# A change to a kernel

A Trainium2 kernel in raw Bass. Each change is traced through the code before it is run; then its result is given, and at the end why.

## The inputs

From the reference program:

~~~python
D_MODEL = 1024
BATCH = 1
SEQ = 256
DEPTH = 2
GRID_W = 64
CTX_LEN = 256
HEAD_DIM = 64
EPS = 1e-6
NEG = -1e30
FOURIER_WIDTH = D_MODEL // 2
FOURIER_GROUPS = 4
FOURIER_GROUP_CH = FOURIER_WIDTH // FOURIER_GROUPS
WIN_Q_HEADS = (D_MODEL // 2) // HEAD_DIM
WIN_KV_HEADS = 2
WIN_RADIUS = 128
WIN_BLOCK = 128
EV_IN_WIDTH = FOURIER_WIDTH + (WIN_Q_HEADS + 2 * WIN_KV_HEADS) * HEAD_DIM
EV_OUT_WIDTH = FOURIER_WIDTH + WIN_Q_HEADS * HEAD_DIM
NA_HEADS = D_MODEL // HEAD_DIM
NA_KH = 8
NA_KW = 16
ROPE_THETA = 10000.0
ROPE_FREQS = HEAD_DIM // 4
D_FF = ((8 * D_MODEL // 3 + 255) // 256) * 256
N_EVEN = (DEPTH + 1) // 2
N_ODD = DEPTH // 2
DEPTH_2 = 1
N_META = 16
D_HY = 512
HY_GROUPS = 8
HY_SHORT = 3
HY_EMB = 33
HY_BANDS = (HY_EMB - 1) // 2
HY_FFN = 64
HY_TARGET = 1e-2
HY_DECAY_HI = 0.3
HY_DECAY_LO = 1.5
D_RG = 1024
RG_HEADS = 8
RG_HEAD_DIM = D_RG // RG_HEADS
RG_CONV = 4
RG_C = 8.0
PEER_HEADS = 8
N_KEYS = 128
N_EXPERTS = N_KEYS * N_KEYS
D_KEY = 256
def setup_inputs(seed=0):
    out = dict(first_inputs(seed))
    for name, value in second_inputs(seed + 1).items():
        if name != "x":
            out[name + "_2"] = value
    return out
def setup_inputs(seed=0):
    import zlib
    import numpy as np
    out = dict(_drawn_inputs(seed))
    spreads = {}
    factors = {'norm1_g': 5.924,
     'norm2_g': 3.662,
     'ev_q_norm': 8.0,
     'ev_k_norm': 8.0,
     'ev_sink': 8.0,
     'od_q_norm': 8.0,
     'od_k_norm': 8.0,
     'od_rel_bias': 8.0,
     'g_final_2': 24.985,
     'b_gate_2': 54.832,
     'hy_freq_2': 37.477,
     'rg_gate_b_2': 200.0,
     'g_ffn_2': 200.0,
     'meta_2': 8.0,
     'g_mix_2': 8.0,
     'hy_conv_b_2': 8.0,
     'hy_w1_2': 2.699,
     'hy_b1_2': 2.699,
     'hy_w2_2': 2.814,
     'hy_b2_2': 3.702,
     'hy_w3_2': 2.704,
     'hy_b3_2': 3.581,
     'rg_conv_b_2': 64.0,
     'rg_gate_w_2': 18.192,
     'rg_lambda_2': 60.672}
    for name, (base, spread) in spreads.items():
        noise = np.random.default_rng([zlib.crc32(name.encode()), seed]).standard_normal(out[name].shape)
        drawn = base * np.exp(spread * noise) if base else spread * noise
        out[name] = __import__('jax').numpy.asarray(drawn.astype(out[name].dtype))
    for name, factor in factors.items():
        out[name] = (out[name] * factor).astype(out[name].dtype)
    return out
~~~

## The kernel

This version passes the check below. Parts that the changes do not touch are left out, as marked.

~~~python
from contextlib import ExitStack
import numpy as np
import concourse.bass as bass
from concourse import mybir
F32 = mybir.dt.float32
F32R = mybir.dt.float32r
U32 = mybir.dt.uint32
ALU = mybir.AluOpType
ACT = mybir.ActivationFunctionType
AX = mybir.AxisListType.X
P = 128
D = 1024
DC = D // P
L = 256
C = 256
T = L + C
QT = L // P
FF = 2816
FC = FF // P
HD = 64
EPS = 1e-6
NEG = -1e30
META = 16
LT = META + L
HY = 512
HC = HY // P
RC = 8
EMB = 33
HF = 64
FQ = 384
TTW = [128, 128, LT - 256]
KEYS = 128
# ... lines 33 to 38 stand in the diff
RING = 6
PARTS = 3
LB = 3
LOWEST = -3.0e38
OWN1 = 3
OWNP = 5
CONDW = 42
GROUP = 2
STREAM = [("ada0a", 16), ("ev_in", 10), ("ada0b", 32), ("ada1a", 16), ("ev_out", 8), ("ffn_gu0", 2 * FC), ("ffn_d0", FC),
          ("od_in", 24), ("ada1b", 32), ("od_out", 8), ("ffn_gu1", 2 * FC), ("ffn_d1", FC),
          ("w_in2a", 16), ("rg_gate0", 2), ("w_in2b", 12), ("w_in2c", 6), ("rg_gate1", 2), ("w_in2d", 10), ("rg_out", 8),
          ("hy_out", 4), ("w_out2", 8), ("wq", 16), ("peer0", AHEAD), ("peerx", EXTRA),
          ("peer", 2 * KEYS - DONE)]
SLOT = {}
_at = 0
for _n, _c in STREAM:
    SLOT[_n] = _at
    _at += _c
NSLOTS = _at
SPLIT = ("ev_in", "ev_out", "ffn_gu0", "ffn_d0", "od_in", "ffn_gu1", "ffn_d1", "w_in2a", "w_in2b", "w_in2c", "w_in2d",
         "wq", "peer0", "peer")
ORD = {}
KIND = []
_n = [0, 0]
for _name, _c in STREAM:
    _k = _name in SPLIT
    ORD[_name] = _n[_k]
    for _i in range(_c):
        KIND.append((_k, _n[_k], _name, _i))
        _n[_k] += 1
HALF = RING // 2
_base = SLOT["peerx"]
KEEP = [(_base + HALF + _i) % RING for _i in range(HALF)]
# ... lines 72 to 81 stand in the diff
    LAST.append(_held[_r][-1] if _r in _held else None)
    _held.setdefault(_r, []).append(_s)
    LOADS.append(len(_held[_r]))
TILES = [("ev_in", 10), ("ev_out", 8), ("ffn_gu0", 2 * FC), ("ffn_d0", 8), ("od_in", 16), ("od_out", 8),
         ("ffn_gu1", 2 * FC), ("ffn_d1", 8), ("w_in2a", 16), ("rg_gate0", 16), ("w_in2b", 12),
         ("w_in2c", 6), ("rg_gate1", 16), ("w_in2d", 10), ("rg_out", 8), ("hy_out", 8), ("w_out2", 8), ("wq", 16), ("peer0", AHEAD)]
TILE = {}
_at = 0
for _n, _c in TILES:
    TILE[_n] = _at
    _at += _c
PARAMS = [("c", 16), ("ada_b", 96), ("n1g", 16), ("n2g", 16), ("gmix", 8), ("gffn", 8), ("qkg", 4),
          ("sink", 8), ("hcw", 36), ("hcb", 12), ("hskip", 4), ("rcw", 64), ("rcb", 16), ("rgb", 32),
          ("rlam", 16), ("bgate", 16), ("hyb", 4)]
MIX = [(_n, _j) for _n in ("w_in2a", "w_in2b", "w_in2c", "w_in2d") for _j in range(dict(TILES)[_n])]
PAR = {}
_at = 0
for _n, _c in PARAMS:
    PAR[_n] = _at
    _at += _c
NPAR = _at
X0 = 0
H0 = 4096
P0 = 12288
SQ0 = 20480
# ... lines 107 to 124 left out
XC0, RG0, IG0, TG0, HFW0 = (14144 + 2176 * _i for _i in range(5))
# ... lines 126 to 172 left out
def extra_until(q):
    return 0 if q < 0 else min(EXTRA * DC, DC + (EXTRA - 1) * DC * (q + 1) // EXTRA_HALVES)
# ... lines 175 to 180 left out
ROUNDS = (KEYS - 2 - DONE) // 3
def up_block(e):
    return 2 * (e - 1) - DONE
def spread_block(e):
    return min(2 * e + 3, KEYS + e) - DONE
def build(nc, t, out):
    with ExitStack() as ctx:
        small_zone = ctx.enter_context(nc.sbuf_tensor("small_zone", [P, NSMALL], F32))
        ring = ctx.enter_context(nc.sbuf_tensor("weight_ring", [P, RING * 1024], F32))
# ... lines 190 to 221 left out
        w_parts = ctx.enter_context(nc.sbuf_tensor("w_parts", [P, PARTS * 2 * 1024], F32R))
# ... lines 223 to 234 left out
        wp = [w_parts[:, r * 2048:(r + 1) * 2048].rearrange("p (h n) -> p h n", h=2) for r in range(PARTS)]
        ap_ = a_parts[:, :].rearrange("p (r h n) -> p r h n", r=3, h=2)
        twins = [ctx.enter_context(nc.psum_tensor(f"banks{2 * i}", [P, 1024], F32)) for i in range(4)]
        bank = [twins[i // 2][:, i % 2 * 512:(i % 2 + 1) * 512] for i in range(8)]
# ... lines 239 to 259 left out
        kept = [ring[:, r * 1024 + j * L:r * 1024 + (j + 1) * L] for r in KEEP for j in range(1024 // L)]
# ... lines 261 to 265 left out
        landed = [sem(f"weights_landed{r}") for r in range(RING)]
# ... lines 267 to 366 left out
        gate_psum = sem("expert_gates_summed")
        gate_copied = sem("expert_gates_copied")
        extra_ready = sem("extra_expert_products_ready")
        extra_gelu = sem("extra_expert_gelu_ready")
        extra_gated = sem("extra_expert_activations_gated")
        fin_hi = sem("input_high_parts")
        seeded = sem("residual_in_sum")
# ... lines 374 to 377 left out
        gate_kept = sem("later_gates_copied")
# ... lines 379 to 387 left out
        ea_ready = sem("expert_activations_ready")
        ev_used = sem("expert_activations_used")
# ... lines 390 to 431 left out
        mask_e = view(MASKE0, QT, T)
        bias = [[view(BIAS0 + (2 * qt + g) * 8 * L, 8, L) for g in range(2)] for qt in range(QT)]
        mask_o = view(MASKO0, QT, L)
        stat = view(ST0, 4, 2 * UNITS)
        QKN = [5, 16]
        CHUNKS = [[(4 + j, T, j // 4, SQ0 + j * T, R0 + j * T) for j in range(5)],
                  [(j, [L, T][j // 8], 2 + j // 8, SQ10 + j % 2 * T, R10 + j % 2 * T) for j in range(16)]]
        def keys_of(l, qt):
            return T if l == 1 or qt < QT else C
        def pairs(l):
            return [(pair, qt) for pair in range(ATT[l]["pairs"]) for qt in range(ATT[l]["qt"])]
        def head(half):
            return slice(64 * half, 64 * half + 64)
        def evacuated(eng, name, count):
            eng.wait_ge(tile_free, TILE[name] + count)
        VBANKS = [[3, 6, 7, 2], [0, 1, 3, 6]]
        def down_blocks(m):
            return min(FC, (FC * (m + 1) - 1) // 8 + 3)
        block = ctx.enter_context(nc.Block())
        @block.sync
        def _(sp):
            def load(s):
                sp.dma_start(slot(s), t["stream"][s, :, :]).then_inc(landed[PLACE[s]], 16)
            for s in range(RING):
                load(s)
# ... lines 457 to 464 stand in the diff
                    return extra_ready, i + 1
                if name in ("ada0a", "ada1a") and KIND[last + 1][0]:
                    return ada_rows, 1 + (name == "ada1a")
                if KIND[last + 1][0]:
                    return tile_free, TILE[name] + dict(TILES)[name]
                return blocks_used, n + 2
            s = RING
            while s < NSLOTS:
                sem_, v = release(s)
                run = 1
                while (s + run < NSLOTS and release(s + run) == (sem_, v + run)
                       and PLACE[s + run] == (PLACE[s] + run) % RING and LAST[s + run] == s + run - RING):
                    run += 1
                if run < 2 * RING or LAST[s] != s - RING:
                    sp.wait_ge(sem_, v)
                    load(s)
                    s += 1
                    continue
                with sp.Fori(0, run // RING) as i:
                    for j in range(RING):
                        sp.wait_ge(sem_, i * RING + (v + j))
                        src = t["stream"][bass.ds(i * RING + (s + j), 1), :, :].rearrange("a p n -> p (a n)")
                        sp.dma_start(slot(s + j), src).then_inc(landed[PLACE[s + j]], 16)
                s += run // RING * RING
# ... lines 489 to 493 left out
        def _(pe):
            def weights(s, i=None):
                v = 16 * LOADS[s]
                pe.wait_ge(landed[PLACE[s]], v if i is None else i * 16 + v)
                return slot(s).rearrange("p (k m) -> p k m", k=8)
            def bank_of(n, i=None):
                if n >= LB:
                    pe.wait_ge(tile_free, n - LB + 1 if i is None else i * RING + (n - LB + 1))
                return bank[n % LB]
            def project(name, count, rhs, w, start=0, until=None, normed_by=None):
                s0, n0 = SLOT[name], TILE[name]
                def tile(j, i=None):
                    wb = weights(s0 + j, i)
                    o = bank_of(n0 + j, i)
                    for k in range(DC):
                        if j == 0 and normed_by is not None:
# ... lines 510 to 518 left out
                rounds = count // RING
                if rounds >= 2:
                    with pe.Fori(0, rounds) as i:
                        for j in range(RING):
                            tile(j, i)
                    rest = range(rounds * RING, count)
# ... lines 525 to 528 left out
            def packed(name, tiles, chunks, rhs, w):
                for m in range(tiles):
                    o = bank_of(TILE[name] + m)
                    for k in range(chunks):
                        b = m * chunks + k
                        if b % 8 == 0:
                            wb = weights(SLOT[name] + b // 8)
# ... lines 536 to 539 left out
            def ada(phase, name, b, row, first, last):
                wb = weights(SLOT[name] + b).rearrange("p k m -> p (k m)")
# ... lines 542 to 586 left out
            def project_and_sum(name, rhs, w, k, phase=None):
                for m in range(DC):
                    project(name, DC, rhs, w, m, m + 1)
                    if m == 0 and phase is not None:
# ... lines 591 to 717 left out
            def split_block(n, i=None, parts=None):
                pe.wait_ge(w_lo, n + 1 if i is None else i * RING + (n + 1))
                return (fwp if parts is None else parts)[n % PARTS].rearrange("p h (k m) -> p h k m", k=DC)
            def split_tile(name, j, w, i=None, k_norm=None):
                wb = split_block(ORD[name] + j, i)
                o = bank_of(TILE[name] + j, i)
                for k in range(DC):
                    if k_norm is not None:
# ... lines 726 to 745 left out
            def gate_up(l, w):
                name = f"ffn_gu{l}"
                rounds = 2 * FC // RING
                split_first(name, w, 2 * l + 1)
                for j in range(2, RING):
                    split_tile(name, j, w)
                with pe.Fori(1, rounds) as i:
                    for j in range(RING):
                        split_tile(name, j, w, i)
                for j in range(rounds * RING, 2 * FC):
# ... lines 756 to 830 left out
            def rg_gates(d):
                pe.wait_ge(xc_ready, d + 1)
                name = f"rg_gate{d}"
                for m in range(16):
                    o = bank_of(TILE[name] + m)
                    if m % 8 == 0:
                        wb = weights(SLOT[name] + m // 8)
# ... lines 838 to 975 left out
            for e in range(AHEAD):
                query_tile("peer0", e)
            evacuated(pe, "peer0", AHEAD)
# ... lines 979 to 981 left out
                    mm = pe.transpose(bank[n][:, tt * P:(tt + 1) * P], view(at, QT, P)[:, tt, :], ident)
                mm.then_inc(picks_t, 1)
            pe.wait_ge(picks_copied, 3)
            one1, one2 = view(OH10, 16, P), second_rows[:, :].rearrange("p (j n) -> p j n", j=16)
            def extra_step(n):
                x, k = divmod(n, DC)
                wb = weights(SLOT["peerx"] + x) if k == 0 else slot(SLOT["peerx"] + x).rearrange("p (k m) -> p k m", k=8)
                if k == 0 and x >= 2:
                    pe.wait_ge(extra_gelu, x - 1)
                mm = pe.matmul(bank[5 + x % 2][:, 0:L], wb[:, k, :], N2[:, k, :], start=(k == 0), stop=(k == DC - 1))
                if k == DC - 1:
                    mm.then_inc(extra_ready, 1)
            def gate_tokens(q):
                h = q % 2
                pe.wait_ge(oh1, (q + 1) * OWN1)
                pe.wait_ge(oh2, q + 1)
                if q >= 2:
                    pe.wait_ge(gate_copied, q - 1)
                for j in range(8):
                    if j == OWN1:
                        pe.wait_ge(oh1_act, q + 1)
                    if j == OWNP:
                        pe.wait_ge(oh1_pool, q + 1)
                    mm = pe.matmul(twins[h][:, j * P:(j + 1) * P], one1[:, 8 * h + j, :], one2[:, 8 * h + j, :],
# ... lines 1006 to 1023 stand in the diff
                pe.wait_ge(w_lo, B + b + 1 if i is None else i * RING + (B + b + 1))
                w = wp[(B + b) % PARTS].rearrange("p h (k m) -> p h k m", k=DC)
                o = bank[e % 3]
                def high_product(k):
                    return pe.matmul(o[:, :], w[:, 0, k, :], n2p[:, :, k, :], start=(k == 0), stop=(k == DC - 1))
                def low_product(k):
                    return pe.matmul(o[:, 0:L], w[:, 1, k, :], n2p[:, 0, k, :], start=False, stop=False)
                high_product(0).then_inc(parts_begun, 1)
                low_product(0)
                for k in range(1, DC):
                    low_product(k)
                    mm = high_product(k)
                mm.then_inc(eu_ready, 1)
            def spread(e, b, i=None, last=False):
                pe.wait_ge(ea_ready, e + 1 if i is None else i * 3 + (e + 1))
                pe.wait_ge(w_lo, B + b + 1 if i is None else i * RING + (B + b + 1))
                for n in range(4):
                    for m, (ha, hw) in enumerate(TERMS):
                        mm = pe.matmul(acc[n][:, :], ap_[:, e % 3, ha, (n // 2) * P:(n // 2 + 1) * P],
                                       wp[(B + b) % PARTS][:, hw, (n % 2) * 512:(n % 2 + 1) * 512], start=False,
                                       stop=(last and m == 2), skip_group_check=True)
                        if n == 0 and m == 0:
                            mm.then_inc(parts_begun, 1)
                    if last:
                        mm.then_inc(acc_ready, 1)
                if not last:
# ... lines 1050 to 1055 stand in the diff
                up(e + 2, up_block(e + 2))
                spread(e, spread_block(e))
            with pe.Fori(1, ROUNDS) as i:
                for e in range(DONE, DONE + 3):
                    up(e + 2, up_block(e + 2), i)
                    spread(e, spread_block(e), i)
            for e in range(DONE + 3 * ROUNDS, KEYS):
                if e + 2 < KEYS:
                    up(e + 2, up_block(e + 2))
                spread(e, spread_block(e), last=(e == KEYS - 1))
        @block.scalar
        def _(act):
            links = [0]
            def link(ins):
                links[0] += 1
                ins.then_inc(act_chain, 1)
                act.wait_ge(act_chain, links[0])
            def square(k, c):
                if c == DC - 1:
                    act.activation(stat[:, 3, 0:1], ones[:, 0:1], ACT.Sqrt)
                evacuated(act, BEFORE[k], c + 1)
                if k == 4:
                    act.activation(norms[4]["sq"][:, c, META:LT], HR[:, c, META:LT] if c >= 3 else X[:, c, 0:L],
                                   ACT.Square).then_inc(squares_ready, 1)
                    return
# ... lines 1081 to 1086 left out
            def norm(k):
# ... lines 1088 to 1094 left out
                if k == 2:
                    high("od_in", PARTS - 1, begun=False)
                if k == 4:
                    high_mix(1)
                if k == 0:
                    ada_copy(0)
                    for b in range(PARTS - 1):
                        high("ev_in", b)
# ... lines 1103 to 1120 left out
            def project_in(l, name, j, first):
                if l == 0 and j == 0:
                    high(name, PARTS - 1)
# ... lines 1124 to 1131 left out
                if j + PARTS < dict(STREAM)[name]:
                    high(name, j + PARTS)
# ... lines 1134 to 1150 left out
            def attention(l):
                u0 = l * PAIRS
                us = pairs(l)
                for i in range(PAIRS + 2):
                    if l == 0 and i == PAIRS:
                        for b in range(PARTS - 1):
                            high("ev_out", b, None, owp)
# ... lines 1158 to 1173 left out
            def high(name, b, i=None, parts=None, begun=True):
                s, n = SLOT[name] + b, ORD[name] + b
                v = 16 * LOADS[s]
                act.wait_ge(landed[PLACE[s]], v if i is None else i * 16 + v)
                if n >= PARTS and begun:
                    act.wait_ge(parts_begun, n - PARTS + 2 if i is None else i * RING + (n - PARTS + 2))
                parts = fwp if parts is None else parts
                act.activation(parts[n % PARTS][:, 0, :], slot(s), ACT.Copy).then_inc(w_hi, 1)
            def high_mix(b):
                high(*MIX[b], None, mwp)
            def ffn(l, w):
                name = f"ffn_gu{l}"
                for m in range(FC):
# ... lines 1187 to 1190 left out
                    for b in (2 * m + 3, 2 * m + 4):
                        if b < 2 * FC:
                            high(name, b)
                        else:
                            high(f"ffn_d{l}", b - 2 * FC)
                done = PARTS
                for m in range(DC):
                    until = down_blocks(m)
                    for b in range(done, until):
                        high(f"ffn_d{l}", b)
                    done = until
                    if l == 0:
                        if m == DC - 1:
                            for b in range(PARTS - 1):
                                high("od_in", b)
# ... lines 1206 to 1213 left out
            def before_ffn(l):
                for c in range(DC):
                    if l == 0 and c + PARTS - 1 < DC:
                        high("ev_out", c + PARTS - 1, None, owp)
                    if c == DC - 1:
                        for b in range(PARTS - 1):
                            high(f"ffn_gu{l}", b)
                        high(f"ffn_gu{l}", PARTS - 1, begun=False)
# ... lines 1222 to 1255 left out
            for j in range(14, 16):
                high("od_in", j + 5)
                qk_root(1, j)
            high("od_in", 21)
            v_rows_out(0)
            for b in (22, 23):
                high("od_in", b)
# ... lines 1263 to 1348 left out
            for c in range(DC):
                if c == DC - 1:
                    for b in range(PARTS - 1):
                        high("wq", b, None, query_parts["wq"])
                square(5, c)
            norm(5)
            high("wq", PARTS - 1, None, query_parts["wq"])
# ... lines 1356 to 1363 left out
            for j in range(16):
# ... lines 1365 to 1368 left out
                if j < 15:
                    high(name, b, None, query_parts[name])
# ... lines 1371 to 1373 left out
            high("peer0", PARTS - 1, None, query_parts["peer0"])
            gates = view(0, KEYS, L)
            for e in range(AHEAD):
                if e == AHEAD - 2:
# ... lines 1378 to 1381 left out
                act.activation(gates[:, e, :], b[:, 0:L], ACT.Gelu_apprx_tanh).then_inc(tile_free, 1)
                if e + PARTS < AHEAD:
                    high("peer0", e + PARTS, None, query_parts["peer0"])
# ... lines 1385 to 1387 left out
            act.wait_ge(picks_copied, 3)
            for src, at in ((E1T0, NE1T0), (GT0, NGT0)):
                act.activation(view(at, L), view(src, L), ACT.Copy, scale=-1.0).then_inc(negated, 1)
            act.wait_ge(negated, 2)
            one1 = view(OH10, 16, P)
            later = view(AHEAD * L, L, KEYS - AHEAD)
            gt, ne1, ngt = view(GT0, L), view(NE1T0, L), view(NGT0, L)
            def first_rows(q):
                if q >= 2:
                    act.wait_ge(gate_psum, q - 1)
                rows = one1[:, 8 * (q % 2) + OWN1:8 * (q % 2) + OWNP, :]
                for m in range(OWNP - OWN1):
                    j = 8 * q + OWN1 + m
                    last = act.activation(rows[:, m, :], iota, ACT.Square, bias=ne1[:, j:j + 1])
                last.then_inc(key_distance, 1)
                act.wait_ge(key_distance, q + 1)
                for m in range(OWNP - OWN1):
                    j = 8 * q + OWN1 + m
                    last = act.activation(rows[:, m, :], rows[:, m, :], ACT.Relu, bias=gt[:, j:j + 1], scale=ngt[:, j:j + 1])
                last.then_inc(oh1_act, 1)
            def gates_out(q):
                act.wait_ge(gate_psum, q + 1)
                act.activation(later[:, 8 * q:8 * q + 8, :],
                               twins[q % 2][:, :].rearrange("p (t e) -> p t e", t=8)[:, :, AHEAD:], ACT.Copy).then_inc(gate_kept, 1)
            def extra(x):
                act.wait_ge(extra_ready, x + 1)
                act.activation(kept[x], bank[5 + x % 2][:, 0:L], ACT.Gelu_apprx_tanh).then_inc(extra_gelu, 1)
            act.wait_ge(w_lo, ORD["peer0"] + AHEAD)
            for q in range(L // 8 + 2):
                if q >= 2:
                    gates_out(q - 2)
                if q < L // 8:
                    first_rows(q)
                for x in range(EXTRA):
                    if extra_until(q - 3) < (x + 1) * DC <= extra_until(q - 2):
                        extra(x)
            act.wait_ge(gate_copied, L // 8)
            s0 = SLOT["peer"]
            def copy_half(e, i=None):
                n = e + 1 - DONE
                act.wait_ge(eu_ready, n if i is None else i * 3 + n)
                act.activation(view(HALF0 + e % 3 * L, L), bank[e % 3][:, L:2 * L], ACT.Copy).then_inc(half_copied, 1)
            def gelu(e, i=None):
                n = e + 1 - DONE
# ... lines 1432 to 1438 stand in the diff
            gelu(DONE)
            for e in range(DONE, DONE + 3):
                high("peer", up_block(e + 2), None, wp)
                copy_half(e + 1)
                high("peer", spread_block(e), None, wp)
                gelu(e + 1)
            with act.Fori(1, ROUNDS) as i:
                for e in range(DONE, DONE + 3):
                    high("peer", up_block(e + 2), i, wp)
                    copy_half(e + 1, i)
                    high("peer", spread_block(e), i, wp)
                    gelu(e + 1, i)
            for e in range(DONE + 3 * ROUNDS, KEYS):
                if e + 2 < KEYS:
                    high("peer", up_block(e + 2), None, wp)
                if e + 1 < KEYS:
                    copy_half(e + 1)
                high("peer", spread_block(e), None, wp)
                if e + 1 < KEYS:
                    gelu(e + 1)
            act.activation(stat[:, 3, 0:1], ones[:, 0:1], ACT.Sqrt)
            def final_root(tt):
                act.wait_ge(yvar_ready, tt + 1)
                act.activation(stat[:, 1, tt:tt + 1], stat[:, 1, tt:tt + 1], ACT.Sqrt, bias=small("eps"),
                               scale=1.0 / D).then_inc(ystd_ready, 1)
            for n in range(4):
# ... lines 1465 to 1469 left out
        def _(dve):
# ... lines 1471 to 1475 left out
            def ts(o, a, s1, s2, op0, op1=None):
                if op1 is None:
# ... lines 1478 to 1658 left out
            def low(name, b, i=None, parts=None):
                s, n = SLOT[name] + b, ORD[name] + b
                dve.wait_ge(w_hi, n + 1 if i is None else i * RING + (n + 1))
                parts = fwp if parts is None else parts
# ... lines 1663 to 1969 left out
                    dve.tensor_copy(pair_rows(CHF, tt, g), pair_rows(CH, tt, g))
                    last = dve.tensor_copy(pair_rows(CLF, tt, g), pair_rows(CL, tt, g))
                link(last)
                for half, (rank, dst) in enumerate(((CHF0, E1F0), (CLF0, E2F0))):
                    span = slice(2 * g * TOPK, 2 * (g + 1) * TOPK)
                    link(tt_(EQ, view(rank, QT, P)[:, :, span].unsqueeze(3).broadcast_to([P, QT, 2 * TOPK, TOPK]),
                             ranks.unsqueeze(1).unsqueeze(1).broadcast_to([P, QT, 2 * TOPK, TOPK]), ALU.is_equal))
                    for tt in range(QT):
                        e = EQ[:, tt].rearrange("p (j n) k -> p j n k", j=2)
                        key = TIh[:, tt * PH + 2 * g:tt * PH + 2 * g + 2, half, :]
                        last = tt_(e, e, key.unsqueeze(2).broadcast_to([P, 2, TOPK, TOPK]), ALU.mult)
                    link(last)
                    link(dve.tensor_reduce(view(dst, QT, P)[:, :, span], EQ, AX, ALU.add))
            dve.wait_ge(cs_exp, 1)
            GS = view(GM0, NP)
            link(dve.tensor_reduce(GS, GV, AX, ALU.add))
            link(dve.reciprocal(GS, GS))
            tt_(GV, GV, GS.unsqueeze(2).broadcast_to([P, NP, TOPK]), ALU.mult).then_inc(picks_ready, 1)
            dve.wait_ge(picks_copied, 3)
            dve.wait_ge(ks_copied, 8)
            keys = bank[4][:, 0:P]
            dve.tensor_copy(keys, iota).then_inc(psum_iota, 1)
            dve.wait_ge(psum_iota, 1)
            one1, one2 = view(OH10, 16, P), second_rows[:, :].rearrange("p (j n) -> p j n", j=16)
            later = view(AHEAD * L, L, KEYS - AHEAD)
# ... lines 1995 to 2001 stand in the diff
            def rows(i=None):
                def col(v, j, n=1):
                    return v[:, j:j + n] if i is None else v[:, bass.ds(i * 16 + j, n)]
                for g in range(2):
                    if i is not None:
                        dve.wait_ge(gate_psum, i * 2 + (g - 1))
                    tt_(one2[:, 8 * g:8 * g + 8, :], col(e2, 8 * g, 8).unsqueeze(2).broadcast_to([P, 8, P]),
                        keys.unsqueeze(1).broadcast_to([P, 8, P]), ALU.is_equal).then_inc(oh2, 1)
                    for j in range(8 * g, 8 * g + OWN1):
                        ts(one1[:, j, :], keys, col(e1, j), col(gt, j), ALU.is_equal, ALU.mult).then_inc(oh1, 1)
                    if i is not None:
                        gate_ahead(g, i)
            rows()
            with dve.Fori(1, L // 16) as i:
                rows(i)
            for h in range(2):
                gate_ahead(h)
# ... lines 2019 to 2027 stand in the diff
                dve.wait_ge(a_hi, e + 1)
                tt_(ap_[:, e % 3, 1, :], a, ap_[:, e % 3, 0, :].bitcast(F32), ALU.subtract).then_inc(ea_ready, 1)
            def add_halves(e, i=None):
                n = e + 1 - DONE
                dve.wait_ge(half_copied, n if i is None else i * 3 + n)
                o = bank[e % 3]
                tt_(o[:, 0:L], o[:, 0:L], view(HALF0 + e % 3 * L, L), ALU.add).then_inc(half_sum, 1)
            def activate(e, i=None):
                p = bank[e % 3][:, 0:L]
                n = e + 1 - DONE
                dve.wait_ge(gelu_ready, n if i is None else i * 3 + n)
                c = e - AHEAD
                g = later[:, :, c:c + 1] if i is None else later[:, :, bass.ds(i * 3 + c, 1)]
                tt_(p.unsqueeze(2), p.unsqueeze(2), g, ALU.mult).then_inc(a_full, 1)
                dve.wait_ge(a_full, n if i is None else i * 3 + n)
                if i is not None:
                    dve.wait_ge(ev_used, i * 3 + (e - 2))
                elif e >= 3:
                    dve.wait_ge(ev_used, e - 2)
                dve.tensor_copy(ap_[:, e % 3, 0, :], p).then_inc(a_hi, 1)
                dve.wait_ge(a_hi, e + 1 if i is None else i * 3 + (e + 1))
                tt_(ap_[:, e % 3, 1, :], p, ap_[:, e % 3, 0, :].bitcast(F32), ALU.subtract).then_inc(ea_ready, 1)
# ... lines 2050 to 2055 stand in the diff
            activate(DONE)
            for e in range(DONE, DONE + 3):
                low("peer", up_block(e + 2), None, wp)
                add_halves(e + 1)
                low("peer", spread_block(e), None, wp)
                activate(e + 1)
            with dve.Fori(1, ROUNDS) as i:
                for e in range(DONE, DONE + 3):
                    low("peer", up_block(e + 2), i, wp)
                    add_halves(e + 1, i)
                    low("peer", spread_block(e), i, wp)
                    activate(e + 1, i)
            for e in range(DONE + 3 * ROUNDS, KEYS):
                if e + 2 < KEYS:
                    low("peer", up_block(e + 2), None, wp)
                if e + 1 < KEYS:
                    add_halves(e + 1)
                low("peer", spread_block(e), None, wp)
                if e + 1 < KEYS:
                    activate(e + 1)
            dve.wait_ge(gfinal_in, 16)
            y, gf = view(Y0, QT, 2, 512), view(GF0, 2, 512)
            def final_mean(tt):
                dve.wait_ge(ysq_ready, 2 * tt + 2)
                v = stat[:, 1, tt:tt + 1]
# ... lines 2081 to 2092 left out
        def _(pool):
# ... lines 2094 to 2153 left out
            def low(name, b):
                s, n = SLOT[name] + b, ORD[name] + b
# ... lines 2156 to 2160 left out
            for b in range(AHEAD):
# ... lines 2162 to 2165 left out
            def stage(slot, j, i=None):
                w = 8 - OWNP
                for n, at in enumerate((E1T0, GT0)):
                    v = view(at, L + 16)
                    last = pool.tensor_copy(staged[:, slot, n, 0:w], v[:, j:j + w] if i is None else v[:, bass.ds(i * 16 + j, w)])
                last.then_inc(keys_staged, 1)
            def first_rows(g):
                for n in range(8 - OWNP):
                    last = pool.tensor_scalar(one1[:, 8 * g + OWNP + n, :], iota, staged[:, g, 0, n:n + 1],
                                              staged[:, g, 1, n:n + 1], ALU.is_equal, ALU.mult)
                last.then_inc(oh1_pool, 1)
            stage(0, OWNP)
            for g in range(2):
                pool.wait_ge(keys_staged, g + 1)
                if g:
                    pool.wait_ge(oh1_pool, g)
                stage(1 - g, 8 * g + 8 + OWNP)
                first_rows(g)
            with pool.Fori(1, L // 16) as i:
                for g in range(2):
                    pool.wait_ge(gate_psum, i * 2 + (g - 1))
                    pool.wait_ge(keys_staged, i * 2 + (g + 1))
                    pool.wait_ge(oh1_pool, i * 2 + g)
                    stage(1 - g, 8 * g + 8 + OWNP, i)
                    first_rows(g)
            pool.wait_ge(extra_gelu, EXTRA)
# ... lines 2192 to 2197 stand in the diff
            pool.dma_start(view(GF0, D), t["g_final"].rearrange("(a n) -> a n", a=1).broadcast_to([P, D])).then_inc(gfinal_in, 16)
def tables():
    f = np.float32
    smalls = np.zeros((P, NSM), f)
    smalls[:, SM["ident"]:SM["ident"] + P] = np.eye(P)
    smalls[:, SM["ones"]:SM["ones"] + P] = 1
    smalls[:, SM["eps"]] = EPS
    smalls[:, SM["block"]:SM["block"] + P] = np.kron(np.eye(2), np.ones((64, 64)))
    perm = np.zeros((P, P), f)
    for m in range(P):
        if m % 32 < 16:
            perm[m + 16, m] = -1
        else:
            perm[m - 16, m] = 1
    smalls[:, SM["perm"]:SM["perm"] + P] = perm
    smalls[:, SM["iota"]:SM["iota"] + P] = np.arange(P)
    smalls[:, SM["iota16"]:SM["iota16"] + 16] = np.arange(16)
    smalls[::32, SM["strip"]:SM["strip"] + 4] = np.eye(4)
    smalls[:, SM["pick"]:SM["pick"] + 12] = (np.arange(P) % 32)[:, None] == np.arange(12)
    tok = np.arange(L)
    inv = np.power(f(10000.0), -np.arange(16, dtype=f) / f(16)).astype(f)
    ang = np.concatenate([(tok // 64).astype(f)[:, None] * inv, (tok % 64).astype(f)[:, None] * inv], 1)
    cos, sin = np.ones((P, T), f), np.zeros((P, T), f)
    for m in range(P):
        a = ang[:, (m % 64) // 32 * 16 + m % 16].astype(np.float64)
# ... lines 2223 to 2226 left out
    chan = np.concatenate([np.cos(c) * scale, np.sin(c) * scale], 1)
    toks = np.stack([np.cos(n), -np.sin(n)]).reshape(2, 2, P, L).transpose(2, 0, 1, 3).reshape(P, -1)
    dft_even = np.concatenate([chan, toks], 1).astype(f)
# ... lines 2230 to 2253 left out
    z = np.concatenate([tt[:, None], np.cos(bw), -np.sin(bw)], 1)
    return dict(smalls=smalls, rope_cos=cos, rope_sin=sin, dft_even=dft_even, mask_even=mask_even,
                mask_odd=np.ascontiguousarray(mask_odd), dft_cos=rows(np.cos(a), FQ), dft_sin=rows(np.sin(a), FQ),
                idft_cos=rows(((np.cos(a) * wf) / N).T, LT), idft_sin=rows(((np.sin(a) * wf) / N).T, LT),
                decay=np.concatenate([rows(dec, HY), rows(decb, HY)], 1), hyena_z=z.T.astype(f))
def tiled(w):
    k, m = w.shape[0] // P, w.shape[1] // P
    return packed8(w.reshape(k, P, m, P).transpose(2, 0, 1, 3).reshape(m * k, P, P))
def packed8(parts):
    return np.ascontiguousarray(parts.reshape(-1, 8, P, P).transpose(0, 2, 1, 3)).reshape(-1, P, 8 * P)
def by_token(w):
    return np.ascontiguousarray(w.reshape(4, 2, P, 2, 512).transpose(3, 0, 2, 1, 4)).reshape(-1, P, 8 * P)
def woven(a, b):
    return np.stack([a, b], 1).reshape(-1, P, 8 * P)
def layout(x):
    pair = np.concatenate([np.arange(64) + 64 * h for j in range(4) for h in (j, j + 4)])
    ev_in, ev_out = x["ev_w_in"][0], x["ev_w_out"][0]
    od_in = x["od_w_in"][0]
    ev_in = np.concatenate([ev_in[:, :512], ev_in[:, 512 + pair], ev_in[:, 1024:]], 1)
    ev_out = np.concatenate([ev_out[:512], ev_out[512 + pair]], 0)
    u = np.ascontiguousarray(x["peer_u_2"][0].reshape(KEYS, KEYS, DC, P).transpose(1, 3, 2, 0)).reshape(KEYS, P, D)
    v = x["peer_v_2"][0].reshape(KEYS, KEYS, D).transpose(1, 0, 2)
    parts = {
        "ev_in": tiled(ev_in), "ev_out": tiled(ev_out),
        "od_in": np.concatenate([tiled(od_in[:, :2 * D]), by_token(od_in[:, 2 * D:])], 0), "od_out": tiled(x["od_w_out"][0]),
        "hy_out": tiled(x["hy_out_2"][0]),
# ... lines 2280 to 2286 stand in the diff
    parts["w_in2a"], parts["w_in2b"], parts["w_in2c"], parts["w_in2d"] = w2[:16], w2[16:28], w2[28:34], w2[34:]
    gates = packed8(x["rg_gate_w_2"][0].reshape(32, P, P))
    parts["rg_gate0"], parts["rg_gate1"] = gates[:2], gates[2:]
    for l in range(2):
        ada = x["ada_w"][l].reshape(DC, P, 6, 1024).transpose(2, 0, 1, 3).reshape(48, P, 1024)
        parts[f"ada{l}a"], parts[f"ada{l}b"] = ada[:16], ada[16:]
        parts[f"ffn_gu{l}"] = woven(tiled(x["ffn_w_gate"][l]), tiled(x["ffn_w_up"][l]))
        parts[f"ffn_d{l}"] = tiled(x["ffn_w_down"][l])
    stream = np.empty((NSLOTS, P, 1024), np.float32)
    for name, count in STREAM:
        assert parts[name].shape[0] == count, (name, parts[name].shape)
        stream[SLOT[name]:SLOT[name] + count] = parts.pop(name)
    def cols(a):
        a = np.asarray(a)
        return a.reshape(-1, P).T
    def twice(a):
        return np.concatenate([a, a])[:, None]
    def pad(a):
        return np.concatenate([a, np.zeros(P - HF, np.float32)])[:, None]
    vals = {
        "c": np.stack([x["c"][0].reshape(DC, P).T, x["c_ctx"].reshape(DC, P).T], 2).reshape(P, 16),
        "ada_b": cols(x["ada_b"]), "n1g": cols(x["norm1_g"]), "n2g": cols(x["norm2_g"]),
        "gmix": cols(x["g_mix_2"]), "gffn": cols(x["g_ffn_2"]),
        "qkg": np.concatenate([twice(x[n][0]) for n in ("ev_q_norm", "ev_k_norm", "od_q_norm", "od_k_norm")], 1),
        "sink": np.broadcast_to(x["ev_sink"], (P, 8)),
# ... lines 2312 to 2314 left out
        "hyb": np.concatenate([pad(x["hy_b1_2"][0]), pad(x["hy_freq_2"][0, 0]), pad(x["hy_b2_2"][0]), pad(x["hy_freq_2"][0, 1])], 1),
    }
    params = np.concatenate([vals[n] for n, _ in PARAMS], 1)
# ... lines 2318 to 2322 left out
    return dict(
        stream=stream, params=params, xT=x["x"][0].T, ctxT=x["ctx"][0].T, metaT=x["meta_2"].T, rel_bias=rb,
        hy_w1=x["hy_w1_2"][0], hy_w2=x["hy_w2_2"][0],
        hy_w3=np.concatenate([x["hy_w3_2"][0], x["hy_b3_2"]], 0),
# ... lines 2327 to 2343 left out
~~~

## The check

Each version is built for the chip and then run in the instruction-level simulator with its race detector on. The run must end, and the outputs must be finite and agree with the reference within bounds. A version can fail by a data race, a semaphore race, a deadlock, NaN or inf, wrong values, a read of memory that it has not written, or a refusal by the build. The simulator fills memory that was never written with NaN and refuses most reads of bytes that still belong to an earlier tile. The race detector takes semaphore waits and drains, with what follows from them, as order. Queue order serves between TensorE's matmuls and transposes, except in the row-tile case below; on another engine it does not order a compute instruction's write after an earlier compute instruction's read, whatever the distance. It also counts as data races, when nothing orders them, two engines on one PSUM bank and 32-partition quadrant, reads included; two matmuls from different row tiles of one tiling mode into one bank and quadrant; and two Pool instructions in which different Q7 cores both read or both write the same 16 partitions, the cores being counted from each operand's start partition. A wait on an engine's compute instruction covers its earlier compute instructions. Most reads of SBUF or PSUM bytes last written under another tensor's name are refused, padding included.

## Change 1, to the kernel above

~~~diff
--- before.py
+++ after.py
@@ -33,6 +33,7 @@
 AHEAD = 37
 EXTRA = 12
 DONE = AHEAD + EXTRA
+FIRST = 6
 EXTRA_HALVES = 28
 PH = 8
 TOPK = 16
@@ -72,10 +73,10 @@
 PLACE, LOADS, LAST = [], [], []
 _held = {}
 for _s, (_k, _o, _name, _i) in enumerate(KIND):
-    if _name == "peerx" or _name == "peer" and _i < EXTRA:
+    if _name == "peerx" or _name == "peer" and _i < FIRST + EXTRA:
         _r = (_base + _i % HALF) % RING
     elif _name == "peer":
-        _r = (_base + HALF + _i - EXTRA) % RING
+        _r = (_base + HALF + _i - FIRST - EXTRA) % RING
     else:
         _r = _s % RING
     PLACE.append(_r)
@@ -457,8 +458,8 @@
             def release(s):
                 last = LAST[s]
                 split, n, name, i = KIND[last]
-                if KIND[s][2] == "peer" and EXTRA <= KIND[s][3] < EXTRA + HALF:
-                    return ea_ready, (KIND[s][3] - EXTRA + 1) * (1024 // L)
+                if KIND[s][2] == "peer" and FIRST + EXTRA <= KIND[s][3] < FIRST + EXTRA + HALF:
+                    return ea_ready, FIRST + (KIND[s][3] - FIRST - EXTRA + 1) * (1024 // L)
                 if split:
                     return w_lo, n + 1
                 if name == "peerx":
@@ -1006,18 +1007,26 @@
                                    start=True, stop=True)
                 mm.then_inc(gate_psum, 1)
             pe.wait_ge(ks_copied, 8)
-            for q in range(L // 8):
-                for n in range(extra_until(q - 1), extra_until(q)):
-                    extra_step(n)
-                gate_tokens(q)
-            pe.wait_ge(extra_gelu, EXTRA)
             acc = [bank[4 + n] for n in range(4)]
-            for n in range(4):
+            def seed(n):
                 for j in range(4):
                     c, tt = (n % 2) * 4 + j, n // 2
                     mm = pe.matmul(acc[n][:, j * P:(j + 1) * P], HR[:, c, META + tt * P:META + (tt + 1) * P], ident,
                                    start=(j == 0), stop=False, skip_group_check=True)
-            mm.then_inc(seeded, 1)
+                mm.then_inc(seeded, 1)
+            for q in range(L // 8):
+                for n in range(extra_until(q - 1), extra_until(q)):
+                    extra_step(n)
+                if q == L // 8 - 3:
+                    seed(3)
+                if q == L // 8 - 2:
+                    pe.wait_ge(extra_gelu, EXTRA - 1)
+                    seed(1)
+                if q == L // 8 - 1:
+                    pe.wait_ge(extra_gelu, EXTRA)
+                    seed(2)
+                gate_tokens(q)
+            seed(0)
             pe.wait_ge(gate_copied, L // 8)
             B = ORD["peer"]
             def up(e, b, i=None):
@@ -1050,6 +1059,7 @@
                     mm.then_inc(ev_used, 1)
             for e in range(DONE):
                 spread(e, e)
+            pe.wait_ge(gate_kept, L // 8)
             up(DONE, DONE)
             up(DONE + 1, DONE + 1)
             for e in range(DONE, DONE + 3):
@@ -1432,7 +1442,7 @@
                 act.wait_ge(half_sum, n if i is None else i * 3 + n)
                 b = bank[e % 3][:, 0:L]
                 act.activation(b, b, ACT.Gelu_apprx_tanh).then_inc(gelu_ready, 1)
-            act.wait_ge(seeded, 1)
+            act.wait_ge(seeded, 4)
             for b in range(DONE + 2):
                 high("peer", b, None, wp)
             copy_half(DONE)
@@ -1995,7 +2005,10 @@
             e1, e2, gt = view(E1T0, L), view(E2T0, L), view(GT0, L)
             gates = view(0, KEYS, L)
             def gate_ahead(h, i=None):
-                dve.wait_ge(gate_kept, L // 8 - 1 + h if i is None else i * 2 + (h - 1))
+                if i is None and h == 1:
+                    dve.wait_ge(gate_psum, L // 8)
+                else:
+                    dve.wait_ge(gate_kept, L // 8 - 1 + h if i is None else i * 2 + (h - 1))
                 a = (gates[:, 0:AHEAD, L - 16 + 8 * h:L - 8 + 8 * h] if i is None
                      else gates[:, 0:AHEAD, bass.ds(i * 16 + (8 * h - 16), 8)]).rearrange("p e t -> p t e")
                 tt_(a, twins[h][:, :].rearrange("p (t e) -> p t e", t=8)[:, :, 0:AHEAD], a, ALU.mult).then_inc(gate_copied, 1)
@@ -2019,9 +2032,12 @@
             dve.wait_ge(gate_copied, L // 8)
             s0 = SLOT["peer"]
             def gated(e):
-                a = kept[e] if e < EXTRA else gates[:, e - EXTRA, :]
-                if e < EXTRA:
-                    dve.wait_ge(extra_gated, e + 1)
+                x = e - FIRST
+                if 0 <= x < EXTRA:
+                    a = kept[x]
+                    dve.wait_ge(extra_gated, x + 1)
+                else:
+                    a = gates[:, e if x < 0 else e - EXTRA, :]
                 if e >= 3:
                     dve.wait_ge(ev_used, e - 2)
                 dve.tensor_copy(ap_[:, e % 3, 0, :], a).then_inc(a_hi, 1)
@@ -2050,6 +2066,7 @@
             for e in range(DONE):
                 low("peer", e, None, wp)
                 gated(e)
+            dve.wait_ge(gate_kept, L // 8)
             for b in range(DONE, DONE + 2):
                 low("peer", b, None, wp)
             add_halves(DONE)
@@ -2192,6 +2209,8 @@
             pool.wait_ge(gate_kept, L // 8)
             later = view(AHEAD * L, L, KEYS - AHEAD)
             for x in range(EXTRA):
+                if x:
+                    pool.wait_ge(ev_used, x)
                 a = kept[x].unsqueeze(2)
                 pool.tensor_tensor(a, a, later[:, :, x:x + 1], ALU.mult).then_inc(extra_gated, 1)
             pool.wait_ge(ea_ready, KEYS)
@@ -2280,7 +2299,7 @@
         "rg_out": tiled(x["rg_out_2"][0]), "w_out2": tiled(x["w_out_2"][0]), "wq": tiled(x["peer_wq_2"][0]),
         "peer0": u[:AHEAD],
         "peerx": u[AHEAD:DONE],
-        "peer": np.concatenate([v[AHEAD:DONE], v[:AHEAD], u[DONE:DONE + 2], woven(u[DONE + 2:], v[DONE:-2]), v[-2:]], 0),
+        "peer": np.concatenate([v[:FIRST], v[AHEAD:DONE], v[FIRST:AHEAD], u[DONE:DONE + 2], woven(u[DONE + 2:], v[DONE:-2]), v[-2:]], 0),
     }
     w2 = x["w_in_2"][0]
     w2 = tiled(np.concatenate([w2[:, 1536:3584], w2[:, :1536], w2[:, 3584:]], 1))
~~~

### Trace

Step 1. The hunks, in order.
- `FIRST = 6`: a new constant.
- `PLACE` hunk: the first 18 "peer" slots, formerly 12, go into the three ring places not in `KEEP`. The rest use all six.
- `release`: the `ea_ready` case moves to peer indices 18..20, with values 6 + 4, 8, 12.
- PE: `seed(n)` becomes a function. Bank 7 is seeded at q = 29, bank 5 at q = 30, bank 6 at q = 31 and bank 4 after the loop, with one `seeded` increment each.
- PE: a `gate_kept` wait is added before `up(DONE, ...)`.
- ACT: `seeded` is awaited at 4.
- DVE `gate_ahead`: the final h = 1 call waits `gate_psum` 32 instead of `gate_kept` 32.
- DVE `gated`: the order becomes six ahead experts, twelve extras, then the other ahead experts.
- DVE: a `gate_kept` wait is added before block DONE.
- Pool: `ev_used` is awaited before each extra product after the first.
- `layout`: the V rows are reordered.

Step 2. Do data and indices agree? The V rows are `v[:6]`, `v[37:49]`, `v[6:37]`, which is 6 + 12 + 31 = 49 blocks. `gated(0..5)` takes `gates[:, 0..5]`. `gated(6)` takes `kept[0]` and `gated(17)` takes `kept[11]`. `gated(18)` takes gates index 6 and `gated(48)` takes 36. These match block for block, and the total of "peer" is unchanged.

Step 3. Ring places. Peerx i sits at base + i%3, and peer 0..17 continue at base + i%3. Peer 0 follows peerx 9 and waits `extra_ready`; peer 3 follows peer 0 and waits `w_lo`. Peer 18 goes to base + 3, a `KEEP` slot holding `kept[0..3]`. Those are read by `gated(6..9)`, so `ea_ready` must reach 10, and 6 + 4 = 10. Peers 19 and 20 give 14 and 18, covering `gated(13)` and `gated(17)`. Peer 21 goes to base + 6, which is base, last held by peer 15; peer 24 follows peer 18. From there the spacing is six, as the `Fori` loads need. `ea_ready` 10 needs only peer blocks up to 9, already requested before slot 18, so the queue does not lock. The placement closes.

Step 4. Seeds against the banks' other users. `extra_until(27)` = min(96, 8 + 88) = 96, so all extra matmuls are issued by q = 27. Expert 10 uses bank 5 and expert 11 uses bank 6.
- `seed(1)` (bank 5) comes after `extra_gelu` 11, which counts ACT's read of expert 10.
- `seed(2)` (bank 6) comes after `extra_gelu` 12.
- `seed(3)` uses bank 7, which no printed line of this phase touches.
- `seed(0)` uses bank 4, where DVE reads `keys`. `gate_tokens(31)` waits `oh1` 96 and `oh2` 32, so every `rows` read has ended.

Does PE's wait at q = 30 lock? ACT performs `extra(10)` in its q = 27 trip, where `gates_out(25)` needs `gate_psum` 26. `extra(11)` falls in the q = 29 trip and needs `gate_psum` 28. PE has passed both. No cycle.

Step 5. Accumulation bits. Each seed has `start=(j == 0)` on its own bank. The Trainium skill's PSUM page says the first matmul clears the bits over the whole bank and quadrants, and later ones overwrite where a bit is clear. The four 128-column pieces therefore land once each, and the spreads add to them. `seeded` reaches 4 after `seed(0)`, which is issued last, so ACT's wait still covers `gate_tokens(31)`.

Step 6. The DVE tail. After the loop, `for h in range(2): gate_ahead(h)` runs with i None. For h = 0 it waits `gate_kept` 31, so `gates_out(30)` is finished, and reads `twins[0]`, banks 0 and 1. For h = 1 it now waits `gate_psum` 32 and reads `twins[1][:, :].rearrange(...)[:, :, 0:AHEAD]`. With eight groups of 128 columns over 1024, groups 0..3 lie in bank 2 and groups 4..7 in bank 3.

On ACT, trip q = 33 runs `gates_out(31)`. It waits `gate_psum` 32 and reads `twins[31 % 2]`, again `twins[1]`, columns `AHEAD:` of the same eight groups, banks 2 and 3. It increments `gate_kept` to 32 on completion.

Is anything ordering the two? ACT's `gate_copied` wait of 32 stands after `gates_out(31)`, not before it. DVE's new `dve.wait_ge(gate_kept, L // 8)` comes after all 49 `gated` calls, much later than `gate_ahead(1)`. The `gate_kept` 31 from h = 0 covers `gates_out(30)` only. PE's `gate_psum` 32 releases both readers. Nothing orders them.

Step 7. Could disjoint columns save it? The Trainium skill's PSUM page reports ScalarE-read with VectorE-read on one bank and quadrant as a collision, at the same bytes or at disjoint columns. The check counts reads too. All 128 partitions are used by both, so all four quadrants of banks 2 and 3 are affected. In the loop, `gate_ahead(g, i)` waits `gate_kept` i * 2 + (g - 1), exactly the count of the matching `gates_out`, so earlier trips stay ordered. The fault is confined to the last group.

In time they also meet. ACT's copy covers 8 × 91 = 728 elements and DVE's multiply 8 × 37 = 296, and both may begin once `gate_psum` is 32 and the previous group is finished.

Step 8. Remaining places. PE's `up(DONE)` writes bank 1 and `up(DONE + 1)` bank 2, after `gate_copied` 32 and the new `gate_kept` 32, so ACT's last read precedes them. The spreads before that touch banks 4..7 only. Pool's product x waits `ev_used` x, that is, spread x - 1. `gated(6 + x)` needs product x, so that wait points backward and does not lock. Its operands are all in SBUF. DVE's later `gate_kept` wait orders `add_halves` and the blocks after it, but cannot reach back to `gate_ahead(1)`.

Step 9. Weighing. Placement, data order, seeds and added waits hold. The one fault is the changed wait in `gate_ahead(1)`: DVE and ACT read banks 2 and 3 with nothing between them. It is missing on every schedule, and no value need be wrong for the race detector to report it. The forecast is a data race by PSUM bank conflict.

Verdict before the run: it fails with a data race (chance of passing: 5 in 100).

### Result

The version failed with a data race.

~~~text
PsumBankConflict: PSUM bank conflict (core 0): Activation READ(banks2) and the earlier DVE READ(banks2) both use PSUM bank 2, partitions 0-31, and nothing orders them: the earlier instruction is DVE instruction #1654 and engine Activation is only synchronized with DVE instructions through #1652.
Prior Instruction I-15333 : DVE TensorTensor wait:S[expert_gates_summed]>=32 out=[dt.float32@main_zone_set+248:[[32768, 128], [1, 8], [256, 37]]] in=[dt.float32@banks2_set:[[1024, 128], [128, 8], [1, 37]], dt.float32@main_zone_set+248:[[32768, 128], [1, 8], [256, 37]]] op=AluOpType.mult  update:S[expert_gates_copied]++1
Current Instruction I-12353 : ACT Activation wait:S[expert_gates_summed]>=32 out=[dt.float32@main_zone_set+32040:[[32768, 128], [1, 728]]] in=[dt.float32@banks2_set+37:[[1024, 128], [128, 8], [1, 91]], 0, 1, 0] func=ActivationFunctionType.Copy  update:S[later_gates_copied]++1
~~~

## Trying a fix

Step 6 found this. DVE #1654, reading columns 0..36 of `banks2`, is the last `gate_ahead(1)`. Activation, reading 91 from column 37, is `gates_out(31)`. Both wait only `expert_gates_summed` 32. Making ACT wait `gate_copied` 32 orders them and keeps DVE's new early wait.

~~~diff
--- before.py
+++ after.py
@@ -1417,4 +1417,6 @@
                 last.then_inc(oh1_act, 1)
             def gates_out(q):
+                if q == L // 8 - 1:
+                    act.wait_ge(gate_copied, L // 8)
                 act.wait_ge(gate_psum, q + 1)
                 act.activation(later[:, 8 * q:8 * q + 8, :],
~~~

ACT's last copy now starts after DVE's 32nd gate product, so banks 2 and 3 have one reader at a time. DVE's two last products need only `gate_kept` 31 and `gate_psum` 32, both reached before this wait, so no cycle forms. The added `gate_kept` waits hold PE's `up(DONE + 1)` off bank 2. The main remaining risk is a second fault in the reordered blocks or the early seeds, where left-out lines matter. Chance of passing: 88 in 100.

The patched version passed the check.

The pass confirms that ordering ACT's last copy after DVE's last product removes the conflict; no chip run was made. The patch cures the fault and keeps DVE's earlier wait. It gives up the other direction: ACT's copy must await DVE. The copy also still stands before `high("peer", 0)`, so it cannot overlap the first spread. The later `act.wait_ge(gate_copied, L // 8)` is now redundant.

## Why change 1 failed

The rule that decides the case is in the check and in the Trainium skill's PSUM page: two engines may not use one bank and quadrant at once, reads included, whatever the columns. The kernel before the change waited for `gate_kept` 32 at this place, so DVE followed ACT. That page measured ScalarE and VectorE reads colliding, with error status 1004 and mostly wrong data, so a chip would be expected to raise it wherever the two overlap in time.

The trace in hindsight. Steps 6 and 7 decided it and hold: the two reads share one release, and disjoint columns do not separate them. The counts of step 7, 8 × 91 = 728 and 8 × 37 = 296, match the access patterns in the message.

Recounted and holding: `extra_until(27)` = 96, experts 10 and 11 in ACT trips 27 and 29, ring releases 10, 14 and 18, and `oh1` at 96. The patched version keeps the ring placement, seeds and Pool waits, so its pass settles those doubts for the checker. Step 4's word on bank 7, "no printed line of this phase touches", leaves the left-out lines open.

To carry over. When a wait on another reader's completion is replaced by a wait on the producer, check whether anything still orders the two readers where they are on different engines and use the same PSUM bank and quadrant; disjoint columns and reads on both sides do not excuse it.
